# A change to a kernel

A Trainium2 kernel in raw Bass. Each change is traced through the code before it is run; then its result is given, and at the end why.

## The inputs

From the reference program:

~~~python
D_MODEL = 1024
BATCH = 1
SEQ = 1024
DEPTH = 1
HEAD_DIM = 64
GDN_HEADS = 6
GDN_DIM = GDN_HEADS * HEAD_DIM
GDN_CONV = 4
GDN_CHUNK = 64
NSA_HEADS = 6
NSA_KV_HEADS = 2
NSA_GROUP = NSA_HEADS // NSA_KV_HEADS
NSA_DIM = NSA_HEADS * HEAD_DIM
NSA_KV_DIM = NSA_KV_HEADS * HEAD_DIM
CMP_STRIDE = 16
CMP_LEN = 2 * CMP_STRIDE
SEL_BLOCK = 64
SEL_TOPK = 8
WINDOW = 512
Q_BLOCK = 128
CONV_CH = 256
CONV_WIDTH = 31
MIX_DIM = GDN_DIM + NSA_DIM + CONV_CH
D_FF = 2816
FFN_CONV = 3
ROPE_THETA = 10000.0
EPS = 1e-6
NEG = -1e30
FORCE = 1e4
SPLIT_SIZES = (GDN_DIM, GDN_DIM, GDN_DIM, GDN_DIM, GDN_HEADS, GDN_HEADS,
               NSA_DIM, NSA_KV_DIM, NSA_KV_DIM, NSA_KV_DIM, NSA_KV_DIM, NSA_KV_DIM, NSA_KV_DIM,
               3 * NSA_HEADS, 2 * CONV_CH)
IN_DIM = sum(SPLIT_SIZES)
kernel_name = "hybrid_gdn_nsa_conformer_block"
_drawn_inputs = setup_inputs
def setup_inputs(seed: int = 0) -> dict:
    key = jax.random.key(seed)
    ks = jax.random.split(key, 26)
    f32 = jnp.float32
    nrm = lambda k, shape, sc: jax.random.normal(k, shape, f32) * sc
    gain = lambda k, n: 1.0 + 0.05 * jax.random.normal(k, (DEPTH, n), f32)
    dt = jnp.exp(jax.random.uniform(ks[10], (DEPTH, GDN_HEADS), f32, math.log(1e-3), math.log(1e-1)))
    return {
        "x": jax.random.normal(ks[0], (BATCH, SEQ, D_MODEL), f32),
        "positions": (jnp.arange(SEQ, dtype=jnp.int32)[None, :]
                      + jax.random.randint(ks[1], (BATCH, 1), 0, SEQ, dtype=jnp.int32)),
        "norm_mix_pre": gain(ks[2], D_MODEL),
        "norm_mix_post": gain(ks[3], D_MODEL),
        "norm_ffn_pre": gain(ks[4], D_MODEL),
        "norm_ffn_post": gain(ks[5], D_MODEL),
        "w_in": nrm(ks[6], (DEPTH, D_MODEL, IN_DIM), D_MODEL ** -0.5),
        "w_out": nrm(ks[7], (DEPTH, MIX_DIM, D_MODEL), MIX_DIM ** -0.5),
        "gdn_conv_w": nrm(ks[8], (DEPTH, GDN_CONV, 3 * GDN_DIM), GDN_CONV ** -0.5),
        "gdn_a_log": jnp.log(jax.random.uniform(ks[9], (DEPTH, GDN_HEADS), f32, 1.0, 16.0)),
        "gdn_dt_bias": dt + jnp.log(-jnp.expm1(-dt)),
        "gdn_norm_g": gain(ks[11], HEAD_DIM),
        "nsa_cmp_wk": nrm(ks[12], (DEPTH, CMP_LEN, HEAD_DIM, HEAD_DIM), (CMP_LEN * HEAD_DIM) ** -0.5),
        "nsa_cmp_wv": nrm(ks[13], (DEPTH, CMP_LEN, HEAD_DIM, HEAD_DIM), (CMP_LEN * HEAD_DIM) ** -0.5),
        "nsa_cmp_pe_k": nrm(ks[14], (DEPTH, CMP_LEN, HEAD_DIM), 0.02),
        "nsa_cmp_pe_v": nrm(ks[15], (DEPTH, CMP_LEN, HEAD_DIM), 0.02),
        "cc_dw_w": nrm(ks[16], (DEPTH, CONV_WIDTH, CONV_CH), CONV_WIDTH ** -0.5),
        "cc_dw_b": nrm(ks[17], (DEPTH, CONV_CH), 0.02),
        "cc_ln_g": gain(ks[18], CONV_CH),
        "cc_ln_b": nrm(ks[19], (DEPTH, CONV_CH), 0.02),
        "ffn_w_up": nrm(ks[20], (DEPTH, D_MODEL, 2 * D_FF), D_MODEL ** -0.5),
        "ffn_conv_w": nrm(ks[21], (DEPTH, FFN_CONV, 2 * D_FF), FFN_CONV ** -0.5),
        "ffn_w_down": nrm(ks[22], (DEPTH, D_FF, D_MODEL), D_FF ** -0.5),
    }
def setup_inputs(seed=0):
    import zlib
    import numpy as np
    out = dict(_drawn_inputs(seed))
    spreads = {}
    factors = {'nsa_cmp_pe_k': 22.322, 'nsa_cmp_pe_v': 4.584, 'cc_dw_b': 3.027, 'cc_ln_b': 5.28}
    for name, (base, spread) in spreads.items():
        noise = np.random.default_rng([zlib.crc32(name.encode()), seed]).standard_normal(out[name].shape)
        drawn = base * np.exp(spread * noise) if base else spread * noise
        out[name] = __import__('jax').numpy.asarray(drawn.astype(out[name].dtype))
    for name, factor in factors.items():
        out[name] = (out[name] * factor).astype(out[name].dtype)
    return out
~~~

## The kernel

This version passes the check below. Parts that the changes do not touch are left out, as marked.

~~~python
import math
from contextlib import ExitStack
import numpy as np
import concourse.bass as bass
from concourse import mybir
F32 = mybir.dt.float32
BF16 = mybir.dt.bfloat16
I32 = mybir.dt.int32
F32R = mybir.dt.float32r
ACT = mybir.ActivationFunctionType
ALU = mybir.AluOpType
AX = mybir.AxisListType
P = 128
S = 1024
D = 1024
NT = S // P
KD = D // P
HD = 64
GH = 6
GDIM = GH * HD
CH = 64
NH = 6
# ... lines 23 to 34 left out
NF = DFF // P
# ... lines 36 to 71 left out
def bc(ap, dim, n):
    v = ap.unsqueeze(dim)
    shape = list(v.shape)
    shape[dim] = n
    return v.broadcast_to(shape)
class Count:
    def __init__(self, sem):
        self.sem, self.n = sem, 0
# ... lines 80 to 83 left out
    def settle(self, eng):
        eng.wait_ge(self.sem, self.n)
SPLIT_W = 1.0 / 64
def inv_freq():
    return (1.0 / (np.float32(THETA) ** (np.arange(0, HD, 2, dtype=np.float32) / np.float32(HD)))).astype(np.float32)
PC_GMIX, PC_GFFN, PC_GCONV, PC_CCW, PC_CCB, PC_LNG, PC_LNB, PC_GNG = 0, 8, 16, 52, 114, 116, 118, 120
# ... lines 90 to 92 left out
def gdn_prepare(t):
    steps = [("A1a", t), ("A1r", t), ("A1s", t), ("A1n", t), ("A1b", t), ("A2a", t), ("A2b", t), ("A3a", t), ("A3b", t)]
    for l in range(LEVELS):
        steps.append(("M", t, l))
        if 1 <= l < LEVELS - 1:
            steps.append(("X", t, l))
# ... lines 99 to 105 stand in the diff
    return (0, t + 1) if kind == 0 else win_blocks(t)
RANK_PARTS = 4
GROUPS = [(t, kind, kv) for t in range(NT) for kind in (1, 0) for kv in range(KV)]
def chosen(t):
    return (t + 1) * P > TOPK * SLC
def nsa_scores():
    steps = []
    for t, kind, kv in GROUPS:
        if kind == 1 and kv == 0:
            steps += [("Nq", t, 0), ("Nq", t, 1), ("Nc1", t)]
        if kind == 0 and kv == 0 and chosen(t):
            steps.append(("Nidx", t))
# ... lines 118 to 122 left out
def nsa_blocks(name):
    return [[(name, t, kind, kv, b) for b in range(*key_blocks(t, kind))] for t, kind, kv in GROUPS]
def ring(sizes, ends):
    at, places, after = 0, [], []
# ... lines 127 to 138 left out
THREADS = {
# ... lines 140 to 145 left out
    "v": sum((x + [("Nu",) + group] for x, group in zip(nsa_blocks("NV"), GROUPS)), []),
    "o": sum(([("Nc2", t), ("Nb", t, 1), ("Nc3", t), ("Nb", t, 0), ("No", t)] for t in range(NT)), []),
    "w": [("WO", c) for c in range(KD)],
    "m": [("WM", t) for t in range(3)],
    "p": [("WP", k) for k in range(WO_EARLY)],
# ... lines 151 to 165 stand in the diff
assert not any(list(left) for left in _next.values())
HT = NT // 2
LATE = {
    "n_ph": ("pcol_tp", 3),
# ... lines 170 to 229 left out
def build(nc, a, out, scratch, qkv_mid):
    ctx = ExitStack()
    with ctx:
        sem_names = {}
        def sem(name):
            if name not in sem_names:
                sem_names[name] = ctx.enter_context(nc.semaphore(name))
            return sem_names[name]
        def late(name, value=0):
            early, base = LATE[name]
            return sem(early), base + value
# ... lines 241 to 250 left out
        psum = ctx.enter_context(nc.psum_tensor("psum", [P, 8, 512], F32))
# ... lines 252 to 315 left out
        ident = small([P])
# ... lines 317 to 351 left out
        ss2, rs2 = small([GH]), small([GH])
# ... lines 353 to 400 left out
        Sbd = mix1([3, P])
# ... lines 402 to 406 left out
        vn = mix1([GH, HD])
        on = mix1([GH, HD])
        sq2 = mix1([GH, HD])
# ... lines 410 to 417 left out
        kdec = [mix2([GH, HD]) for _ in range(2)]
        nwq = [mix2([3, 4, CH])]
# ... lines 420 to 427 left out
        pt_p = [mix2r(f"pt_p{c}", [GDIM]) for c in range(2)]
        pt_q = [mix2r(f"pt_q{c}", [GDIM]) for c in range(2)]
# ... lines 430 to 432 left out
        uu = [mix2([GH, HD]) for _ in range(2)]
        nwq.append(mix2([3, 4, CH]))
        QTc = [mix2([GH, CH])]
# ... lines 436 to 505 left out
        def conf_back(pe):
            pe.wait_ge(sem("cc_nrm"), NT)
            for t in range(NT):
                for c in range(2):
                    ins = pe.transpose(x_ps[c][:, t * P:(t + 1) * P], ctok[:, t, c * P:(c + 1) * P], ident)
            ins.then_inc(sem("cc_bk"), 1)
        def conf_spread(act):
            act.wait_ge(sem("cc_ag"), NT)
            act.activation(lnr, lnag[:, :, 1], ACT.Ln, bias=eps_c).then_inc(sem("cc_rt"), 1)
            act.wait_ge(sem("cc_rt"), 1)
            act.activation(lnr, lnr, ACT.Exp, scale=-0.5).then_inc(sem("cc_rs"), 1)
        def conf_act(act):
            act.wait_ge(sem("cc_bk"), 1)
            act.wait_ge(sem("cm_done"), NU_CM)
# ... lines 520 to 532 stand in the diff
            return R.view(p_area + p_at[u], [(k1 - k0) * P])
        def s_use(t, kind, h):
            return 2 * NH * t + NH * (1 - kind) + h
        s_banks = []
        for t, kind, _ in GROUPS:
            k0, k1 = key_blocks(t, kind)
            s_banks += [(4, 5) if k1 - k0 > 4 else (4 + (len(s_banks) + g) % 2,) for g in range(GRP)]
        def s_before(u):
            return max((v for v in range(u) if set(s_banks[v]) & set(s_banks[u])), default=None)
# ... lines 542 to 549 stand in the diff
            sp.dma_start(dtb, a["gdn_dt_bias"][0].partition_broadcast(P)).then_inc(sem("gp_in"), 16)
            sp.dma_start(alog, a["gdn_a_log"][0].partition_broadcast(P)).then_inc(sem("gp_in"), 16)
        def compress_load(sp, w, dst, name):
            for kv in range(KV):
                sp.dma_start(dst[HD * kv:HD * kv + HD], a[w][0].rearrange("l d e -> d l e")).then_inc(sem(name), 16)
        def mixer_loads(sp):
# ... lines 556 to 566 left out
            sp.wait_ge(sem("vc_out"), 6)
# ... lines 568 to 638 left out
        def mixer_pool(pool):
            def I1():
                pool.wait_ge(sem("cm_done"), U_KC + 2)
                pool.memset(vcbd, 0.0).then_inc(sem("kc_zero"), 1)
                pool.memset(vn, 0.0).then_inc(sem("kc_zero"), 1)
                pool.wait_ge(sem("kc_mul"), 4)
# ... lines 645 to 649 left out
            def A1b(t):
# ... lines 651 to 657 left out
                if t >= 2:
                    pool.wait_ge(sem("b_dm"), 2 * t - 2)
                scaled(kdec[t % 2], kn, ED, t).then_inc(sem("g_kk2"), 1)
            def B1(t, c):
# ... lines 662 to 665 left out
                pool.tensor_tensor(Sbd, Sbd, bc(EGL[:, t, c], 2, P), ALU.mult).then_inc(sem("b_dec"), 1)
            def A3a(t):
                if t:
                    pool.wait_ge(sem("g_uwm"), 2 * t)
                pool.tensor_tensor(Drhs, bc(Umask, 1, GH), bc(graw[:, GH * t:GH * t + GH], 2, CH), ALU.mult).then_inc(sem("g_drhs"), 1)
                pool.wait_ge(sem("g_DT"), t + 1)
                pool.tensor_tensor(DTb, DTc, bc(beta[:, GH * t:GH * t + GH], 2, CH), ALU.mult).then_inc(sem("g_DTb"), 1)
            def XT(t, l):
                if l == 0:
                    pool.wait_ge(sem("g_LT"), t + 1)
                    pool.tensor_tensor(Tc, LTc, bc(up1, 1, GH), ALU.mult).then_inc(sem("g_T0"), 1)
                    pool.wait_ge(sem("g_T0"), t + 1)
                    pool.tensor_tensor(Tc, Tc, bc(Ic, 1, GH), ALU.add).then_inc(sem("g_Tc0"), 1)
            def Nc1(t):
                if t == 0:
                    pool.wait_ge(sem("n_pcn"), 1)
                    pool.affine_select(out=csc, in_=csc, compare_op=ALU.is_ge, fill=0.0, base=-(CLEN - 1),
                                       pattern=[[0, NH], [-STRIDE, CH]], channel_multiplier=1).then_inc(sem("n_pc0"), 1)
            def add(t, n):
                if n == 0:
                    pool.wait_ge(sem("n_ot"), t + 1)
                else:
                    pool.wait_ge(sem("n_pt"), pt_use(("Nb", t, 0)) + 1)
# ... lines 689 to 691 left out
            def Nb(t, kind):
# ... lines 693 to 701 left out
        def wo_ready(eng, c):
            if c in WO_DVE:
                eng.wait_ge(*late("wo_lv", WO_DVE.index(c) + 1))
            else:
                eng.wait_ge(*late("wo_lo", len([x for x in range(c + 1) if x not in WO_DVE])))
# ... lines 707 to 710 left out
        def mixer_act(act):
            flat = lambda x: x.rearrange("p h d -> p (h d)")
# ... lines 713 to 724 left out
            def I3():
                act.wait_ge(sem("kcT_mm"), 1)
                act.activation(kcs.rearrange("p k c -> p (k c)"), psum[:, 2, 256:256 + KV * CH], ACT.Copy).then_inc(sem("kcT_out"), 1)
            def I4():
                act.wait_ge(sem("vc_mm"), 1)
                act.wait_ge(sem("kc_zero"), 2)
                for kv, rows in enumerate(ck_rows):
                    vc = psum[rows, 3, HD:2 * HD]
                    for p in range(kv, kv + 2):
                        act.activation(vcbd[rows, p, HD * kv:HD * kv + HD], vc, ACT.Copy).then_inc(sem("vc_out"), 1)
                    act.activation(cv[rows], vc, ACT.Copy).then_inc(sem("vc_out"), 1)
            def A1a(t):
                act.wait_ge(sem("g_qk"), t + 1)
                for i in range(2):
                    act.activation(flat(sq)[:, GDIM * i:GDIM * i + GDIM], psum[:, i, 0:GDIM], ACT.Square).then_inc(sem("g_sq"), 1)
            def A1s(t):
# ... lines 741 to 743 left out
                act.activation(rs, rs, ACT.Exp, scale=-0.5).then_inc(sem("g_rs"), 1)
            def A1b(t):
                act.wait_ge(sem("g_v"), t + 1)
                act.activation(flat(vt), psum[:, 0, 0:GDIM], ACT.Copy).then_inc(sem("g_vt"), 1)
            def A2a(t):
                act.wait_ge(sem("g_t1"), t + 1)
                act.activation(kTn, psum[:, 1, 0:GDIM].rearrange("p (h c) -> p h c", h=3), ACT.Copy).then_inc(sem("g_kT"), 1)
            def A2b(t):
                act.wait_ge(sem("g_t2"), 2 * t + 2)
                act.activation(flat(qT), psum[:, 1, 0:GDIM], ACT.Copy).then_inc(sem("g_qT"), 1)
            def A3a(t):
                act.wait_ge(sem("g_D"), t + 1)
                act.activation(flat(DTc), psum[:, 0, 0:GDIM], ACT.Exp).then_inc(sem("g_DT"), 1)
            def A4(t):
                act.wait_ge(sem("g_uwm"), 2 * t + 1)
# ... lines 759 to 770 stand in the diff
                act.wait_ge(sem("c_ln"), t + 1)
                act.activation(rs2, rs2, ACT.Exp, scale=-0.5).then_inc(sem("c_rs"), 1)
            def Nq(t, kv):
                act.wait_ge(sem("n_ptm"), pt_use(("Nq", t, kv)) + 1)
                act.activation(qstk[kv].rearrange("p g c -> p (g c)"), psum[:, 6, 0:GDIM], ACT.Copy).then_inc(sem("n_pt"), 1)
            def Nc1(t):
                act.wait_ge(sem("n_csc"), t + 1)
                act.activation(flat(csc), flat(csc), ACT.Exp).then_inc(sem("n_cex"), 1)
            def Nc2(t):
                u = pt_use(("Nc2", t))
                act.wait_ge(sem("n_ptm"), u + 1)
                act.activation(ptc.rearrange("p h c -> p (h c)"), psum[:, 6, 0:GDIM], ACT.Copy).then_inc(sem("n_pt"), 1)
            def Nidx(t):
                act.wait_ge(sem("n_ptm"), pt_use(("Nidx", t)) + 1)
                act.activation(selT[0:NSLC], psum[0:NSLC, 6, 0:2 * P].rearrange("p (k c) -> p k c", k=KV), ACT.Copy).then_inc(sem("n_pt"), 1)
            def Nx(t, kind, h):
                k0, k1 = key_blocks(t, kind)
                u = s_use(t, kind, h)
                n = (k1 - k0) * P
# ... lines 790 to 802 stand in the diff
                act.activation(flat(ot)[rows], psum[LO, 7, 0:GDIM], ACT.Copy).then_inc(late("n_ou")[0], 1)
            def No(t):
                act.wait_ge(sem("n_ptm"), pt_use(("No", t)) + 1)
                tok = slice(t * P, (t + 1) * P)
                act.activation(mix[:, 3:6, tok], psum[:, 6, 0:GDIM].rearrange("p (h c) -> p h c", h=3), ACT.Copy).then_inc(sem("n_pt"), 1)
            def WO(c):
                act.wait_ge(*late(f"wo_st{c % 2}", 16 * (c // 2 + 1)))
# ... lines 810 to 816 stand in the diff
                    act.wait_ge(sem("c_m"), 2 * NT)
                    act.wait_ge(*late("n_cv", NT))
                act.activation(wo_p[c], wo_st[c % 2], ACT.Copy, scale=1.0 - SPLIT_W).then_inc(late("wo_hi")[0], 1)
            def WM(t):
                if t:
                    act.wait_ge(sem("c_m"), 2 * NT)
                else:
                    act.wait_ge(sem("n_ptm"), pt_use(("Nq", NT - 1, 1)) + 1)
                mix_split_hi(act, t)
            run(dict(I0=I0, I2=I2, I3=I3, I4=I4, WO=WO, WM=WM, A1a=A1a, A1s=A1s, A1b=A1b, A2a=A2a, A2b=A2b, A3a=A3a, A4=A4, C1=C1, C1s=C1s, Nq=Nq, Nc1=Nc1, Nc2=Nc2,
                     Nidx=Nidx, Nx=Nx, NT=NT_, Nu=Nu, No=No))
        def mixer_dve(v):
            flat = lambda x: x.rearrange("p h d -> p (h d)")
# ... lines 830 to 835 left out
            def I1():
                v.wait_ge(sem("kc_mm"), 1)
                v.wait_ge(sem("kc_zero"), 2)
                for tab, dst in ((cos_t, ck_cos), (sin_t, ck_sin)):
                    for rows in ck_rows:
                        v.tensor_tensor(dst[rows].rearrange("p (c d) -> p c d", d=32), psum[rows, 3, 0:HD].rearrange("p (c d) -> p c d", d=32),
                                        bc(tab[rows, NT], 1, 2), ALU.mult).then_inc(sem("kc_mul"), 1)
            def I2():
                v.wait_ge(*late("kc_hi", 1))
                v.scalar_tensor_tensor(out=kct[:, 1], in0=kct[:, 0], scalar=1.0 - 1.0 / SPLIT_W, in1=ck, op0=ALU.mult, op1=ALU.add)\
# ... lines 846 to 849 left out
            def A1n(t):
                v.wait_ge(sem("g_rs"), t + 1)
                v.scalar_tensor_tensor(out=qn, in0=psum[:, 0, 0:GDIM].rearrange("p (h d) -> p h d", h=GH), scalar=HD ** -0.5,
                                       in1=bc(rs[:, 0:GH], 2, HD), op0=ALU.mult, op1=ALU.mult).then_inc(sem("g_n"), 1)
                v.tensor_tensor(kn, psum[:, 1, 0:GDIM].rearrange("p (h d) -> p h d", h=GH), bc(rs[:, GH:], 2, HD), ALU.mult)\
                    .then_inc(sem("g_n"), 1)
            def A2b(t):
                v.wait_ge(sem("g_t2"), 2 * t + 2)
                v.tensor_copy(nwq[t % 2][:, :, 1:3].rearrange("p h c d -> p h (c d)"), psum[:, 0, 0:GDIM].rearrange("p (h c) -> p h c", h=3)).then_inc(sem("g_qgT"), 1)
            def A3a(t):
                v.wait_ge(sem("g_DTb"), t + 1)
                v.wait_ge(sem("g_kk"), t + 1)
                v.tensor_tensor(flat(LTc), psum[:, 1, 0:GDIM], flat(DTb), ALU.mult).then_inc(sem("g_LT"), 1)
# ... lines 863 to 869 stand in the diff
                v.tensor_tensor(MIc, psum[:, 0, 0:GDIM].rearrange("p (h c) -> p h c", h=GH), bc(nm[:, l], 1, GH), ALU.mult)\
                    .then_inc(sem("g_MIc"), 1)
                if l == 0:
                    v.wait_ge(sem("g_MIc"), LEVELS * t + 1)
                    v.tensor_tensor(Xc, MIc, bc(Ic, 1, GH), ALU.add).then_inc(sem("g_X"), 1)
            def X(t, l):
                v.wait_ge(sem("g_Xm"), 4 * t + l)
                v.wait_ge(sem("g_X"), 5 * t + l)
                v.tensor_tensor(flat(Xc), psum[:, 1, 0:GDIM], flat(Xc), ALU.add).then_inc(sem("g_X"), 1)
            def XT(t, l):
# ... lines 880 to 884 left out
                v.tensor_tensor(Tc, psum[:, 0, 0:GDIM].rearrange("p (h c) -> p h c", h=GH), Tc, ALU.add).then_inc(sem("g_Tc"), 1)
            def B1(t, c):
                rows = (LO, HI)[c]
                n = 2 * t + c
# ... lines 889 to 901 stand in the diff
                v.tensor_reduce(ss2, sq2, AX.X, ALU.add).then_inc(sem("c_ss"), 1)
            def C1n(t):
# ... lines 904 to 912 stand in the diff
                    v.wait_ge(sem("vc_mm"), 1)
                for c in range(2):
                    tok = slice(t * P + c * CH, t * P + (c + 1) * CH)
                    v.scalar_tensor_tensor(out=mix[:, 0:3, tok], in0=psum[:, 2, 0:GDIM].rearrange("p (h c) -> p h c", h=3)[:, :, (HI, LO)[c]],
                                           scalar=gng, in1=zT[:, :, tok], op0=ALU.mult, op1=ALU.mult).then_inc(sem("c_m"), 1)
            gates = gate.rearrange("p t (h k) -> p t h k", k=3)
            heads = lambda ap: ap.rearrange("p (h d) -> p h d", h=NH)
            def Nc1(t):
                v.wait_ge(sem("n_cm"), t + 1)
                ps = heads(psum[:, 4, 0:GDIM])
                then(v.tensor_reduce(cmx, ps, AX.X, ALU.max))
                if t:
                    v.wait_ge(sem("n_ptm"), pt_use(("Nc2", t - 1)) + 1)
                else:
                    v.wait_ge(sem("cc_act"), 2)
                v.tensor_tensor(csc, ps, bc(cmx, 2, CH), ALU.subtract).then_inc(sem("n_csc"), 1)
            def Nc1b(t):
# ... lines 930 to 932 left out
                v.tensor_tensor(csc, csc, bc(csum, 2, CH), ALU.mult).then_inc(sem("n_pcn"), 1)
            def Nc3(t):
# ... lines 935 to 937 left out
                v.tensor_tensor(otmp, heads(psum[:, 7, 0:GDIM]), bc(gates[:, t, :, 0], 2, HD), ALU.mult).then_inc(sem("n_ot"), 1)
            def Nr(t, kv, part):
# ... lines 940 to 955 left out
                else:
                    then(v.tensor_tensor(cmpg, cmpg, cmpe, ALU.add))
                    then(v.tensor_reduce(rank, cmpg, AX.X, ALU.add))
                    if kv == 0 and i4:
                        v.wait_ge(sem("n_ptm"), pt_use(("Nidx", t - 1)) + 1)
                    v.tensor_scalar(selb[:, kv], rank, float(TOPK), NEG, ALU.is_ge, ALU.mult).then_inc(sem("n_sel"), 1)
            def Ns(t, kind, h):
                k0, k1 = key_blocks(t, kind)
                u = s_use(t, kind, h)
                n = (k1 - k0) * P
# ... lines 966 to 968 left out
            def Nb(t, kind):
                v.wait_ge(sem("n_exp"), s_use(t, kind, NH - 1) + 1)
                then(v.reciprocal(coef, psums[:, NH * kind:NH * kind + NH]))
                then(v.tensor_tensor(coef, coef, gates[:, t, :, 1 + kind], ALU.mult))
                v.wait_ge(sem("n_ptm"), pt_use(("Nb", t, kind)) + 1)
                if kind and t:
                    v.wait_ge(sem("n_ptm"), pt_use(("No", t - 1)) + 1)
                elif kind == 0:
                    v.wait_ge(sem("n_acc"), 2 * t + 1)
                grouped = lambda ap: ap.rearrange("p (k g) d -> p k g d", k=KV)
                v.tensor_tensor(grouped(oacc if kind else otmp), psum[:, 6, 0:GDIM].rearrange("p (g k d) -> p k g d", g=GRP, k=KV),
# ... lines 980 to 988 stand in the diff
                    v.tensor_tensor(wo_q[c], wo_st[c % 2], wo_p[c], ALU.subtract).then_inc(late("wo_lv")[0], 1)
            def WM(t):
                mix_split_lo(v, t)
            run(dict(WO=WO, WM=WM, I1=I1, I2=I2, C2=C2, A1r=A1r, A1n=A1n, A2b=A2b, A3a=A3a, A3b=A3b, M=M, X=X, XT=XT, B1=B1, B2=B2, C1r=C1r,
                     C1n=C1n, Nc1=Nc1, Nc1b=Nc1b, Nc3=Nc3, Nr=Nr, Ns=Ns, NT=NT_, Nb=Nb))
        def mixer_pe(pe):
# ... lines 995 to 1001 left out
            def compress(cat, w, col, load, done):
                pe.wait_ge(sem(load), 32)
                for l in range(CLEN):
                    for rows, out_rows in zip((LO, HI), ck_rows):
# ... lines 1006 to 1008 left out
                ins.then_inc(sem(done), 1)
# ... lines 1010 to 1012 left out
            def I2():
                pe.wait_ge(*late("kc_lo", 1))
                pe.wait_ge(sem("gp_exp"), 6)
                pe.transpose(psum[:, 2, 256:256 + KV * CH], kctf, ident).then_inc(sem("kcT_mm"), 1)
            def I3():
                pe.wait_ge(sem("kc_mul"), 4)
# ... lines 1019 to 1023 left out
            flat = lambda x: x.rearrange("p h d -> p (h d)")
# ... lines 1025 to 1060 left out
            def per_chunk(out, lhs, rhs, start=True):
                for h in range(GH):
                    for rows in (LO, HI):
                        ins = pe.matmul(out[rows, h * CH:(h + 1) * CH], lhs[rows, h], rhs[rows, h], start=start, stop=True,
                                        skip_group_check=True)
                return ins
            def A3a(t):
# ... lines 1068 to 1071 left out
                pe.matmul(o, SL, Drhs, start=False, stop=True, skip_group_check=True).then_inc(sem("g_D"), 1)
# ... lines 1073 to 1077 left out
            def M(t, l):
                if l == 0:
                    pe.wait_ge(sem("g_QTc"), t + 1)
# ... lines 1081 to 1085 left out
                per_chunk(psum[:, 0, :], LTc, Xc if l else bc(Ic, 1, GH)).then_inc(sem("g_M"), 1)
# ... lines 1087 to 1102 left out
            def B1(t, c):
                n = 2 * t + c
                rows = (LO, HI)[c]
                pe.wait_ge(sem("g_uw"), 2 * t + 2)
                if n:
                    pe.wait_ge(sem("b_S"), 2 * n)
                else:
                    pe.wait_ge(sem("gp_exp"), 6)
                    pe.wait_ge(sem("kc_mul"), 4)
                    pe.wait_ge(sem("kcT_out"), 1)
                    pe.wait_ge(sem("vc_out"), 6)
# ... lines 1114 to 1140 stand in the diff
                u = pt_use(step)
                if u:
                    pe.wait_ge(sem("n_pt"), u)
            def Nq(t, kv):
                pt_free(("Nq", t, kv))
# ... lines 1146 to 1148 left out
                for g in range(GRP):
                    ins = pe.transpose(psum[:, 6, g * P:(g + 1) * P], qsf[t][:, GRP * kv + g], ident)
                ins.then_inc(sem("n_ptm"), 1)
            def Nc1(t):
                pe.wait_ge(sem("n_pt"), pt_use(("Nq", t, 1)) + 1)
                if t:
                    pe.wait_ge(sem("n_exp"), 2 * NH * t)
                else:
                    pe.wait_ge(sem("kcT_out"), 1)
                o = psum[:, 4, 0:GDIM].rearrange("p (h c) -> p h c", h=NH)
# ... lines 1159 to 1162 left out
            def Nc2(t):
# ... lines 1164 to 1167 left out
                ins.then_inc(sem("n_ptm"), 1)
            def Nc3(t):
                u = pt_use(("Nc2", t))
                pe.wait_ge(sem("n_pt"), u + 1)
# ... lines 1172 to 1177 left out
            def Nidx(t):
# ... lines 1179 to 1182 left out
                ins.then_inc(sem("n_ptm"), 1)
            def Ns(t, kind, h):
                k0, k1 = key_blocks(t, kind)
# ... lines 1186 to 1189 left out
                elif s_before(u) is not None:
                    pe.wait_ge(sem("n_exp"), s_before(u) + 1)
                if kind == 0 and h == 0 and t >= 4:
                    pe.wait_ge(sem("n_pt"), pt_use(("Nidx", t)) + 1)
                for c0 in range(k0, k1, 4):
                    c1 = min(c0 + 4, k1)
                    bank = s_banks[u][(c0 - k0) // 4]
                    o = psum[:, bank, 0:(c1 - c0) * P]
                    last = c1 == k1
                    sel = kind == 0 and t >= 4
                    far_c = kind == 1 and t >= WINDOW // P and c0 == k0
                    ins = pe.matmul(o, qstk[kv][:, g], kT[:, KV * kind + kv, c0 * P:c1 * P], start=True, stop=True, skip_group_check=True)
                    cs = min(c1, t)
                    if sel and cs > c0:
                        pe.matmul(o[:, 0:(cs - c0) * P], selT[:, kv], blk_of[:, c0 * P:cs * P], start=False, stop=True, skip_group_check=True)
                    if far_c:
                        ins = pe.matmul(o[:, 0:P], identb, far, start=False, stop=True, skip_group_check=True)
                    if last:
                        ins = pe.matmul(o[:, (c1 - c0 - 1) * P:], identb, causal, start=False, stop=True, skip_group_check=True)
# ... lines 1209 to 1229 stand in the diff
                if b == k0:
                    if (kind, kv) == (0, 0):
                        pe.wait_ge(sem("n_ot"), t + 1)
                    elif n:
                        pe.wait_ge(*late("n_ou", n))
                own_v = slice(HD * kv, HD * (kv + 1))
                for w, p in ((v_p[:, b, kind], pt_p[x % 2]), (v_q[kind][:, b], pt_q[x % 2])):
                    ins = pe.matmul(psum[LO, 7, 0:GDIM], w[:, own_v], p, start=b == k0 and p is pt_p[x % 2], stop=True, skip_group_check=True)
                if b == k1 - 1:
                    ins.then_inc(sem("n_om"), 1)
            def Nb(t, kind):
                pt_free(("Nb", t, kind))
                pe.wait_ge(*late("n_ou", GROUPS.index((t, kind, 1)) + 1))
                for g in range(GRP):
                    ins = pe.transpose(psum[:, 6, g * P:(g + 1) * P], ot[:, g], ident)
                ins.then_inc(sem("n_ptm"), 1)
            def No(t):
                pt_free(("No", t))
# ... lines 1248 to 1250 left out
                ins.then_inc(sem("n_ptm"), 1)
# ... lines 1252 to 1255 left out
            run(dict(WP=WP, I0=I0, I1=I1, I2=I2, I3=I3, A1a=A1a, A1b=A1b, A2a=A2a, A2b=A2b, A3a=A3a, A3b=A3b, M=M, X=X, XT=XT, A4=A4, B1=B1, B2=B2, B3=B3,
                     C2=C2, Nq=Nq, Nc1=Nc1, Nc2=Nc2, Nc3=Nc3, Nidx=Nidx, Ns=Ns, NT=NT_, NV=NV, Nb=Nb, No=No))
        def mix_split_hi(act, t):
            act.wait_ge(sem("c_m"), 2 * t + 2)
            act.wait_ge(sem("n_pt"), pt_use(("No", t)) + 1)
# ... lines 1261 to 1263 left out
            act.activation(mix_p[mixp_of(t)], mix[:, :, t * P:(t + 1) * P], ACT.Copy, scale=SPLIT_W).then_inc(sem("mx_hi"), 1)
# ... lines 1265 to 1290 left out
        def wout_loads(sp):
            sp.wait_ge(sem("g_v"), NT)
            sp.wait_ge(sem("n_ptm"), pt_use(("Nq", NT - 1, 1)) + 1)
# ... lines 1294 to 1297 left out
            sp.wait_ge(sem("n_sm"), 2 * NH * NT)
            sp.wait_ge(sem("n_ptm"), pt_use(("No", NT - 1)) + 1)
            sp.wait_ge(sem("b_S"), 4 * NT)
# ... lines 1301 to 1315 left out
        def wout_act(act):
            def W1(t):
# ... lines 1318 to 1321 left out
                act.activation(wrs[:, t:t + 1], wss[:, t:t + 1], ACT.Ln, bias=eps_w, scale=1.0 / D).then_inc(late("w_ln")[0], 1)
                act.wait_ge(*late("w_ln", t + 1))
                act.activation(wrs[:, t:t + 1], wrs[:, t:t + 1], ACT.Exp, scale=-0.5).then_inc(late("w_rs")[0], 1)
            def WN(t):
                act.wait_ge(*late("x1", t + 1))
                act.activation(hn2[t % 3], x1[t % 2], ACT.Square, accum_out=wss[:, NT + t:NT + t + 1]).then_inc(late("v_sq")[0], 1)
                act.wait_ge(*late("v_sq", t + 1))
                act.activation(wrs[:, NT + t:NT + t + 1], wss[:, NT + t:NT + t + 1], ACT.Ln, bias=eps_c, scale=1.0 / D).then_inc(late("v_ln")[0], 1)
                act.wait_ge(*late("v_ln", t + 1))
                act.activation(wrs[:, NT + t:NT + t + 1], wrs[:, NT + t:NT + t + 1], ACT.Exp, scale=-0.5).then_inc(late("v_rs")[0], 1)
# ... lines 1332 to 1368 left out
        def wout_pe(pe):
# ... lines 1370 to 1386 left out
            for t in range(2, NT - 2):
                before = KD - 1 if t == 2 else 2
# ... lines 1389 to 1415 left out
        def up_split_hi(act, u):
# ... lines 1417 to 1419 left out
            act.activation(up_p[up_slot(u)], up_st[up_slot(u)], ACT.Copy, scale=1.0 - SPLIT_W).then_inc(late("up_hi")[0], 1)
# ... lines 1421 to 1430 left out
        def up_act(act):
            for s in range(2):
                act.wait_ge(sem(f"x1_st{s}"), 16 * NT // 2)
            for u in range(NU):
# ... lines 1435 to 1438 left out
                act.activation(up_y(u), up_ps[j % 2][:, g], ACT.Copy, scale=tap(2, u)).then_inc(late("up_tap")[0], 1)
# ... lines 1440 to 1613 left out
        def down_pe(pe):
# ... lines 1615 to 1627 left out
            for m in range(2):
                k0 = NF * m
# ... lines 1630 to 1654 left out
        def piece_load(sp, n):
            kind, c = PIECES[n]
            st, _ = piece(n)
# ... lines 1658 to 1764 left out
        def _(sp):
# ... lines 1766 to 1808 left out
        def _(pool):
# ... lines 1810 to 1864 left out
        def _(act):
# ... lines 1866 to 1885 left out
            for i in range(U_KC):
# ... lines 1887 to 1893 left out
                elif i < U_Z:
# ... lines 1895 to 1898 left out
                    act.activation(y_qkv[c % 3], ps, ACT.Copy,
                                   scale=pcol[:, PC_GCONV + 27 + c:PC_GCONV + 28 + c]).then_inc(sem("tap0"), 1)
# ... lines 1901 to 1908 left out
            for t in range(NT):
                act.wait_ge(sem("tm_done"), t + 1)
                act.activation(v_p[:, t], tm_bank("KV", t).rearrange("p (w c) -> p w c", w=4)[:, 1:4:2, :], ACT.Copy,
                               scale=(1.0 / SPLIT_W - 1.0) / SPLIT_W).then_inc(sem("tm_act"), 1)
# ... lines 1913 to 1951 left out
        def _(v):
# ... lines 1953 to 2100 left out
        def _(pe):
# ... lines 2102 to 2185 left out
~~~

## The check

Each version is built for the chip and then run in the instruction-level simulator with its race detector on. The run must end, and the outputs must be finite and agree with the reference within bounds. A version can fail by a data race, a semaphore race, a deadlock, NaN or inf, wrong values, a read of memory that it has not written, or a refusal by the build. The simulator fills memory that was never written with NaN and refuses most reads of bytes that still belong to an earlier tile.

## Change 1, to the kernel above

~~~diff
--- before.py
+++ after.py
@@ -99,7 +99,7 @@
         steps.append(("XT", t, l))
     return steps + [("A4", t)]
 def gdn_scan(t):
-    return [("B1", t, 0), ("B2", t, 0), ("B1", t, 1), ("B2", t, 1), ("B3", t), ("C1", t), ("C1r", t), ("C1s", t), ("C1n", t), ("C2", t)]
+    return [(s, t, c) for c in range(2) for s in ("B1", "B3", "C1", "B2")] + [("C1r", t), ("C1s", t), ("C1n", t), ("C2", t)]
 def win_blocks(t):
     return max(0, t - WINDOW // P), t + 1
 def key_blocks(t, kind):
@@ -151,15 +151,15 @@
 }
 ORDER = (
     "gsgggiisgiisgssssssgstssgssssgsstssggsvvstsssgsssrvgvsgoisgosossggsstssgsvvtggvvstssgosssvvstggosssg"
-    "stsgvsssssgvrtggcsvggvosogogctssgsrvvtggsvtsssggvvvctsssgocgtsssgovvtgsstssgsgovtvssgvtsssvvtggvssco"
-    "gsotcsccggvtsssvvtsgstvssgvvtcsgstcggvtcvsgvovgtcggstssgvrvtssggoctgvcgvvtgcscsocgcgtssgscvvtggtsvgo"
-    "oggvvstgstsgsgscgsgrrrvtgsgvvgtgcsgvtcsggrcsgvrvrstggsrstcgsvvsrtggscsvrtggvsscvostgtggvvgsstggssvtg"
-    "vsstggssccogvvcsgtcgtsgcssvgggcsvvosoggocstgcvrrrtggrctgvgsstgvrvsrtsggrstvgvstrsggvtsvtgrvsvtggtvsc"
-    "vtcgvssvcostggtvgstsvtgvstsvgcvcstgsgocvvsggostggctsgvvtvsgsgscoggcsotsgcrrrvvtggsctcsvgrtvggtvstgrs"
-    "vtvcggvrstgvsctgrvtsvtgsvvvrstsgctgssorgvtggcsvtsgvtcvvgstsvgtgcsvtgsovvtggstssgcvvgvgostsggossgsccg"
-    "gscotsgvrtggrvvrgstggrtvgsstgrrcvvtscgtsvcvtgvgtgsgcvtvrggstgscvvrtrggtcvtsvtvcggsoccvvctcgstggssvtv"
-    "gostvvggstsgmvvtggstssgcvvtggostvvgosoctsvtsgvvtgtsvtcvtvwctsvctvvtwvtvtcvwtvtvtvtcwcccppccvvwwvopmp"
-    "mwwop"
+    "stsgvsssssgvrtggcsvggvosogogcctssgsrvvtggsvtsssggvvvctsssgoccgtsssgovvtgsstssgsgovtvssgvtsssvvtggvss"
+    "cogsotcsccggvtsssvvtsgstvssgvvtcsgstcggvtcvsgvovgtccggstssgvrvtssggoctgvccgvvtgcscsocgcgtssgscvvtggt"
+    "svgooggvvstgstsgsgscgsgrrrvtgsgvvgtgcsgvtccsggrcsgvrvrstggsrstccgsvvsrtggscsvrtggvsscvostgtggvvgsstg"
+    "gssvtgvsstggssccogvvcsgtcgtsgcssvgggccsvvosoggocstgccvrrrtggrctgvgsstgvrvsrtsggrstvgvstrsggvtsvtgrvs"
+    "vtggtvscvtcgvssvcostggtvgstsvtgvstsvgcvcstgsgocvvsggostggcctsgvvtvsgsgscoggccsotsgcrrrvvtggsctcsvgrt"
+    "vggtvstgrsvtvcggvrstgvsctgrvtsvtgsvvvrstsgctgssorgvtggcsvtsgvtccvvgstsvgtgcsvtgsovvtggstssgccvvgvgos"
+    "tsggossgsccggscotsgvrtggrvvrgstggrtvgsstgrrcvvtscgtsvcvtgvgtgsgcvtvrggstgsccvvrtrggtcvtsvtvccggsoccv"
+    "vctcgstggssvtvgostvvggstsgmvvtggstssgcvvtggostvvgosoctsvtsgvvtgtsvtcvtvwcctsvctvvtwvtvtccvwtvtvtvtcw"
+    "cccppccvvwwvopmpmwwop"
 )
 _next = {name: iter(steps) for name, steps in THREADS.items()}
 MIX = [next(_next[name]) for name in ORDER]
@@ -520,13 +520,18 @@
             for c in range(2):
                 act.activation(cact[:, c], x_ps[c], ACT.Silu, scale=pcol[:, PC_LNG + c:PC_LNG + c + 1],
                                bias=pcol[:, PC_LNB + c:PC_LNB + c + 1]).then_inc(sem("cc_act"), 1)
-        nsa_pt = [s for s in MIX if s[0] in ("Nq", "Nc2", "Nidx", "NT", "Nb", "No")]
+        nsa_nt = [s for s in MIX if s[0] == "NT"]
+        nsa_pt = [s for s in MIX if s[0] in ("Nq", "Nc2", "Nidx", "Nb", "No") or s in nsa_nt[::2]]
+        nsa_p3 = nsa_nt[1::2]
         def pt_use(step):
             return nsa_pt.index(step)
-        nsa_nt = [s for s in MIX if s[0] == "NT"]
-        nt_alt = [s for s in nsa_nt[-NT:] if nsa_pt[pt_use(s) - 1] in nsa_nt[-NT:]][::2]
-        def nt_bank(step):
-            return 4 if step in nt_alt else 6
+        def nt_at(step):
+            if step in nsa_p3:
+                return 3, sem("n_p3m"), sem("n_p3"), nsa_p3.index(step)
+            return 6, sem("n_ptm"), sem("n_pt"), pt_use(step)
+        def nt_turned(eng, step):
+            _, turned, _, u = nt_at(step)
+            eng.wait_ge(turned, u + 1)
         def probs(u):
             t, kind, _ = GROUPS[u // GRP]
             k0, k1 = key_blocks(t, kind)
@@ -542,8 +547,7 @@
         def s_psum(u, n):
             return psum[:, s_banks[u][0]:s_banks[u][-1] + 1, :].rearrange("p a b -> p (a b)")[:, 0:n]
         LO, HI = slice(0, CH), slice(CH, P)
-        O_AT = ((HI, 2), (LO, 3))
-        D_AT = (((LO, 3), (HI, 3)), ((LO, 2), (HI, 3)))
+        O_AT = (HI, LO)
         def qkv_back(sp, t):
             sp.dma_start(qkt[t % 2], qkv_mid.rearrange("c p s -> p c s")[:, :, t * P:(t + 1) * P]).then_inc(late(f"qk_in{t % 2}")[0], 16)
         def gate_loads(sp):
@@ -759,12 +763,14 @@
                 act.activation(flat(uu[t % 2]), psum[:, 0, 0:GDIM], ACT.Copy).then_inc(sem("g_uw"), 1)
                 act.wait_ge(sem("g_uwm"), 2 * t + 2)
                 act.activation(nwq[t % 2][:, :, 0:4:3], psum[:, 1, 0:GDIM].rearrange("p (h c d) -> p h c d", h=3, c=2), ACT.Copy, scale=-1.0).then_inc(sem("g_uw"), 1)
-            def C1(t):
-                act.wait_ge(sem("b_o"), t + 1)
+            def C1(t, c):
+                act.wait_ge(sem("b_o"), 2 * t + c + 1)
                 if t:
                     act.wait_ge(sem("c_ss"), t)
-                for rows, bank in O_AT:
-                    act.activation(flat(sq2)[rows], psum[rows, bank, 0:GDIM], ACT.Square).then_inc(sem("c_sq"), 1)
+                    act.wait_ge(sem("c_tp"), t)
+                rows = O_AT[c]
+                act.activation(flat(on)[rows], psum[rows, 2, 0:GDIM], ACT.Copy).then_inc(sem("c_oc"), 1)
+                act.activation(flat(sq2)[rows], psum[rows, 2, 0:GDIM], ACT.Square).then_inc(sem("c_sq"), 1)
             def C1s(t):
                 act.wait_ge(sem("c_ss"), t + 1)
                 act.activation(rs2, ss2, ACT.Ln, bias=eps_c, scale=1.0 / HD).then_inc(sem("c_ln"), 1)
@@ -790,13 +796,13 @@
                 act.wait_ge(sem("n_mx"), u + 1)
                 if p_after[u] is not None:
                     t_, kind_, kv_ = GROUPS[p_after[u] // GRP]
-                    act.wait_ge(sem("n_ptm"), pt_use(("NT", t_, kind_, kv_, key_blocks(t_, kind_)[1] - 1)) + 1)
+                    nt_turned(act, ("NT", t_, kind_, kv_, key_blocks(t_, kind_)[1] - 1))
                 act.activation(probs(u), s_psum(u, n), ACT.Exp,
                                bias=nmx[:, u % 2:u % 2 + 1], accum_out=psums[:, NH * kind + h:NH * kind + h + 1]).then_inc(sem("n_exp"), 1)
             def NT_(*of):
                 x = nsa_nt.index(("NT",) + of)
-                act.wait_ge(sem("n_ptm"), pt_use(("NT",) + of) + 1)
-                act.activation(pt_p[x % 2], psum[:, nt_bank(("NT",) + of), 0:GDIM], ACT.Copy, scale=SPLIT_W).then_inc(late("n_ph")[0], 1)
+                nt_turned(act, ("NT",) + of)
+                act.activation(pt_p[x % 2], psum[:, nt_at(("NT",) + of)[0], 0:GDIM], ACT.Copy, scale=SPLIT_W).then_inc(late("n_ph")[0], 1)
             def Nu(t, kind, kv):
                 rows = (LO, HI)[kv]
                 act.wait_ge(sem("n_om"), GROUPS.index((t, kind, kv)) + 1)
@@ -810,7 +816,7 @@
                 if c == 2:
                     act.wait_ge(sem("n_sm"), 2 * NH * NT)
                 if c == 3:
-                    act.wait_ge(sem("n_ptm"), pt_use(nsa_nt[-1]) + 1)
+                    nt_turned(act, nsa_nt[-1])
                 if c == 6:
                     act.wait_ge(sem("b_S"), 4 * NT)
                 if c == 7:
@@ -863,7 +869,7 @@
             def A3b(t):
                 v.wait_ge(sem("g_qk2"), t + 1)
                 if t >= 2:
-                    v.wait_ge(sem("b_o"), t - 1)
+                    v.wait_ge(sem("b_o"), 2 * t - 2)
                 v.tensor_tensor(flat(QTc[t % 2]), psum[:, 0, 0:GDIM], flat(DTb), ALU.mult).then_inc(sem("g_QTc"), 1)
             def M(t, l):
                 v.wait_ge(sem("g_M"), LEVELS * t + l + 1)
@@ -889,13 +895,13 @@
                 v.wait_ge(sem("b_vm"), n + 1)
                 if n == 0:
                     v.wait_ge(sem("kcT_mm"), 1)
-                v.tensor_tensor(flat(vn)[rows], psum[rows, 2 + c, 0:GDIM], flat(uu[t % 2])[rows], ALU.add).then_inc(sem("b_vn"), 1)
+                v.tensor_tensor(flat(vn)[rows], psum[rows, 2, 0:GDIM], flat(uu[t % 2])[rows], ALU.add).then_inc(sem("b_vn"), 1)
             def B2(t, c):
                 n = 2 * t + c
                 v.wait_ge(sem("b_dm"), n + 1)
                 v.wait_ge(sem("b_dec"), n + 1)
-                for rows, bank in D_AT[c]:
-                    v.tensor_tensor(Sbd[rows, :, rows], Sbd[rows, :, rows], psum[rows, bank, 0:3 * CH].rearrange("p (h c) -> p h c", h=3),
+                for rows in (LO, HI):
+                    v.tensor_tensor(Sbd[rows, :, rows], Sbd[rows, :, rows], psum[rows, 2, 0:3 * CH].rearrange("p (h c) -> p h c", h=3),
                                     ALU.add).then_inc(sem("b_S"), 1)
             def C1r(t):
                 v.wait_ge(sem("c_sq"), 2 * t + 2)
@@ -904,9 +910,8 @@
                 v.wait_ge(sem("c_rs"), t + 1)
                 if t == 0:
                     v.wait_ge(sem("vcbd_in"), 32)
-                for rows, bank in O_AT:
-                    v.tensor_tensor(on[rows], psum[rows, bank, 0:GDIM].rearrange("p (h d) -> p h d", h=GH), bc(rs2[rows], 2, HD), ALU.mult)\
-                        .then_inc(sem("c_on"), 1)
+                v.wait_ge(sem("c_oc"), 2 * t + 2)
+                v.tensor_tensor(on, on, bc(rs2, 2, HD), ALU.mult).then_inc(sem("c_on"), 1)
             def C2(t):
                 v.wait_ge(sem("c_tp"), t + 1)
                 if t == 0:
@@ -980,9 +985,10 @@
                                 grouped(bc(coef, 2, HD)), ALU.mult).then_inc(sem("n_pt"), 1)
             def NT_(*of):
                 x = nsa_nt.index(("NT",) + of)
+                bank, _, done, _ = nt_at(("NT",) + of)
                 v.wait_ge(*late("n_ph", x + 1))
-                v.scalar_tensor_tensor(out=pt_q[x % 2], in0=pt_p[x % 2], scalar=1.0 - 1.0 / SPLIT_W, in1=psum[:, nt_bank(("NT",) + of), 0:GDIM],
-                                       op0=ALU.mult, op1=ALU.add).then_inc(sem("n_pt"), 1)
+                v.scalar_tensor_tensor(out=pt_q[x % 2], in0=pt_p[x % 2], scalar=1.0 - 1.0 / SPLIT_W, in1=psum[:, bank, 0:GDIM],
+                                       op0=ALU.mult, op1=ALU.add).then_inc(done, 1)
             def WO(c):
                 if c in WO_DVE:
                     v.wait_ge(*late("wo_hi", c + 1))
@@ -1114,27 +1120,27 @@
                 if c == 0 and t:
                     pe.wait_ge(sem("c_m"), 2 * t)
                 for p in range(3):
-                    ins = pe.matmul(psum[:, 2 + c, p * P:(p + 1) * P], nwq[t % 2][:, p, 2 * c:2 * c + 2].rearrange("p a d -> p (a d)"), Sbd[:, p],
+                    ins = pe.matmul(psum[:, 2, p * P:(p + 1) * P], nwq[t % 2][:, p, 2 * c:2 * c + 2].rearrange("p a d -> p (a d)"), Sbd[:, p],
                                     start=p == 0, stop=True, skip_group_check=True)
                 ins.then_inc(sem("b_vm"), 1)
             def B2(t, c):
                 rows = (LO, HI)[c]
+                pe.wait_ge(sem("c_oc"), 2 * t + c + 1)
+                pe.wait_ge(sem("c_sq"), 2 * t + c + 1)
+                for h in range(GH):
+                    ins = pe.matmul(psum[(LO, HI)[h % 2], 2, h // 2 * CH:(h // 2 + 1) * CH], kdec[t % 2][rows, h], vn[rows, h],
+                                    start=h < 2, stop=True, skip_group_check=True)
+                ins.then_inc(sem("b_dm"), 1)
+            def B3(t, c):
+                rows = (LO, HI)[c]
+                pe.wait_ge(sem("g_QTc"), t + 1)
                 pe.wait_ge(sem("b_vn"), 2 * t + c + 1)
                 for h in range(GH):
-                    out_rows, bank = D_AT[c][h % 2]
-                    ins = pe.matmul(psum[out_rows, bank, h // 2 * CH:(h // 2 + 1) * CH], kdec[t % 2][rows, h], vn[rows, h],
-                                    start=h < 2, stop=True, skip_group_check=True)
-                ins.then_inc(sem("b_dm"), 1)
-            def B3(t):
-                pe.wait_ge(sem("g_QTc"), t + 1)
-                pe.wait_ge(sem("b_S"), 4 * t + 4)
-                for h in range(GH):
-                    for rows, (out_rows, bank) in zip((LO, HI), O_AT):
-                        ins = pe.matmul(psum[out_rows, bank, h * CH:(h + 1) * CH], QTc[t % 2][rows, h], vn[rows, h], start=False, stop=True,
-                                        skip_group_check=True)
+                    ins = pe.matmul(psum[O_AT[c], 2, h * CH:(h + 1) * CH], QTc[t % 2][rows, h], vn[rows, h], start=False, stop=True,
+                                    skip_group_check=True)
                 ins.then_inc(sem("b_o"), 1)
             def C2(t):
-                pe.wait_ge(sem("c_on"), 2 * t + 2)
+                pe.wait_ge(sem("c_on"), t + 1)
                 pe.wait_ge(sem("b_S"), 4 * t + 4)
                 blocks(2, flat(on), "c_tp")
             def pt_free(step):
@@ -1209,21 +1215,21 @@
                 ins.then_inc(sem("n_sm"), 1)
             def NT_(t, kind, kv, b):
                 step = ("NT", t, kind, kv, b)
-                before = nsa_pt[pt_use(step) - 1] if pt_use(step) else None
-                if step in nt_alt:
-                    pe.wait_ge(sem("n_exp"), 2 * NH * NT)
-                if before in nsa_nt[-NT:] and nt_bank(before) != nt_bank(step):
-                    pe.wait_ge(sem("n_pt"), pt_use(step) - 1)
-                else:
-                    pt_free(step)
+                bank, turned, done, n = nt_at(step)
+                if step == nsa_nt[1]:
+                    pe.wait_ge(sem("kc_mul"), 4)
+                    pe.wait_ge(sem("vc_out"), 6)
+                if n:
+                    pe.wait_ge(done, n)
                 u = s_use(t, kind, GRP * kv)
                 pe.wait_ge(sem("n_exp"), u + GRP)
                 k0, _ = key_blocks(t, kind)
                 for g in range(GRP):
-                    ins = pe.transpose(psum[:, nt_bank(step), g * P:(g + 1) * P], probs(u + g)[:, (b - k0) * P:(b - k0 + 1) * P], ident)
-                ins.then_inc(sem("n_ptm"), 1)
+                    ins = pe.transpose(psum[:, bank, g * P:(g + 1) * P], probs(u + g)[:, (b - k0) * P:(b - k0 + 1) * P], ident)
+                ins.then_inc(turned, 1)
             def NV(t, kind, kv, b):
-                pe.wait_ge(sem("n_pt"), pt_use(("NT", t, kind, kv, b)) + 1)
+                _, _, done, u = nt_at(("NT", t, kind, kv, b))
+                pe.wait_ge(done, u + 1)
                 x = nsa_nt.index(("NT", t, kind, kv, b))
                 n = GROUPS.index((t, kind, kv))
                 k0, k1 = key_blocks(t, kind)
~~~

### Trace

1. Hunks, in order.
 - `gdn_scan`: per chunk B1, B3, C1, B2, then C1r, C1s, C1n, C2.
 - `ORDER`: the second string onward changes by added `c` letters. The first string is context, unchanged.
 - Helpers: `nsa_pt` keeps the even NT steps. `nsa_p3 = nsa_nt[1::2]` goes to bank 3 with new semaphores `n_p3m` and `n_p3`.
 - `O_AT` becomes (HI, LO) and `D_AT` is dropped.
 - ACT: `C1(t, c)` copies to `on` and squares to `sq2`, with new semaphore `c_oc`. `Nx`, `NT_` and `WO` use `nt_turned`.
 - DVE: `A3b` bound is `2 * t - 2`. B1 and B2 read bank 2. C1n works in place on `on`. NT_ increments `done`.
 - PE: B1, B2 and B3 all use bank 2. C2 waits `c_on` t+1. NT_ has new waits at `nsa_nt[1]`. NV waits `done`.

2. Bank 2 arithmetic, chunk 0. B1 writes 128 partitions × 384 columns with `start=p == 0`. `nwq` slots 0:2 give -w in LO and q in HI. DVE B1 reads LO and increments `b_vn`. PE B3(t,0) waits `b_vn` 2t+1, so it does not meet that read, and adds into HI with `start=False`. The Trainium skill's PSUM page says a matmul without `first_mm` adds where the written bit is set, and B1 set it on those columns. For chunk 1, slots 2:4 put q in LO and -w in HI, which matches `O_AT[1]` = LO.

3. Does B2's start on bank 2 destroy the output too early? B2 has `start=h < 2`, which clears the bank's bits on the quadrants it writes and overwrites columns. PE first waits `c_oc` and `c_sq` at 2t+c+1. ACT C1 issues exactly one of each per (t,c), after `b_o` 2t+c+1, so both reads have finished. `b_vn` is already covered by B3 earlier on PE. The next B1 has `b_S` 2n: DVE B2 issues two per chunk, so n=1 needs 2 and n=2 needs 4. C2 transposes into bank 2 after `b_S` 4t+4, and B1(t+1,0) waits `c_m` 2t+2. These counts agree.

4. `QTc` reuse: B3(t-2) increments `b_o` to 2t-2 in all, matching `A3b`'s new bound at t=2 (2) and t=7 (12). `c_on` is now one increment per t, and C2 waits t+1.

5. Is `on` written too early at t=0? C1n's wait `vcbd_in` 32 guarded its write of `on`, whereas ACT C1(0,0) now writes `on[HI]` with no such wait. The aliasing that wait protects is in left-out lines. PE's Nc3(0) (third `o`, first string) precedes B1(0,0) (first `c`, second string), and a wait there would order ACT through `b_o`; Nc3's remaining lines are not printed. This stays open and the verdict does not rest on it. For t>0, `c_tp` t covers `on` and `c_ss` t covers `sq2`.

6. The bank 3 transposes. Bank 3 held the compressed keys and values: DVE I1 reads `psum[rows, 3, 0:HD]`, ACT I4 reads `psum[rows, 3, HD:2 * HD]`. The new lines are `if step == nsa_nt[1]: pe.wait_ge(sem("kc_mul"), 4); pe.wait_ge(sem("vc_out"), 6)`. Who supplies `vc_out`, and when? Only ACT I4 is printed as incrementing it: per kv two copies into `vcbd` plus one into `cv`, so 3 × 2 = 6. It reaches 6 only once I4 has run in full.

7. Where does I4 sit relative to the second NT? The unchanged first string begins `gsgggiisgiisgssssssgstssgssssgsstssggsvvstsssgsssrvgvsgoisgoso`. Letters `i` occur five times in all: four near the start and the fifth in `goisgo`. Letters `t` before that fifth `i`: one in `gstss`, one in `gsstss`, one in `svvsts`. So three NT steps precede it.

8. Is `t` really NT, and is the fifth `i` really I4, since part of THREADS is left out?
 - `v` is printed as NV blocks followed by Nu for each group. The first `vv` is NV(0,1,0,0), Nu(0,1,0), which needs NT(0,1,0,0) earlier. Before it only g, s, i and t occur; g is prepare and s is scores, so `t` carries the NT steps. The first two are (0,1,0,0) and (0,1,1,0).
 - Five init steps I0 to I4 fit five `i`. The third `s` is Nc1(0), after four `i`. PE Nc1(0) waits `kcT_out` 1 from ACT I3, which waits `kcT_mm` from PE I2, which waits `kc_lo`, behind DVE I2's `kc_hi` wait and I1's products. ACT Nc1(0) waits `n_csc`, so I3 as fifth `i` would already have hung the passing code. I3 and the steps leading to it are therefore among the first four, leaving I4 fifth.

9. Walk the queues at the second `t`, x = 1.
 - PE: `nt_at` gives bank 3, `n_p3m`, `n_p3`, n = 0. `kc_mul` 4 is met. PE then stops at `vc_out` ≥ 6, before any transpose, so `n_p3m` remains 0.
 - ACT: in its order NT_ for x = 1 comes before I4. `nt_turned` makes it wait `n_p3m` ≥ 1. ACT blocks there and never reaches I4, so `vc_out` remains 0.
 - The cycle is PE NT[1] → ACT I4 → ACT NT_[1] → PE NT[1].

10. Can anything break the cycle? The Trainium skill's PSUM page calls the ScalarE queue strict FIFO, so I4 cannot pass NT_[1]; a wait on PE likewise holds what follows it. I4's own waits (`vc_mm`, `kc_zero` 2) do not matter, since it is not reached. The older `vc_out` wait in B1(0,0) was harmless, because the first `c` is in the second string, after the fifth `i`. NT[1] comes earlier than that.

11. Remaining places. In `WO`, `nt_turned(act, nsa_nt[-1])` picks whichever bank the last NT used. `Nx` waits the right `turned` count for a reused probability slot. NV waits the matching `done` count. Within bank 3, PE waits `n_p3` n before reuse, incremented by DVE after its read; DVE follows ACT through `n_ph`. These add no earlier fault.

12. Weighing. The scan's move into one bank counts out correctly. The early write of `on` is only open. The circular wait is certain on every schedule and is met near the start, before any GDN scan step. The forecast is a deadlock: PE's second NSA transpose waiting on `vc_out` while ACT waits on `n_p3m` ahead of I4.

Verdict before the run: it deadlocks (chance of passing: 4 in 100).

### Result

The version deadlocked.

~~~text
DeadlockException: Deadlock detected!
simulate(): machine quiescent with 32 timeline(s) still parked — deadlock:
  core 0 I-1761: parked on SemWait { wait: SyncWait { sync_type: semaphore, id: 213, ant_name: Some("n_p3m"), wait_mode: sem_ge_imm, wait_value: Some(1), wait_reg: None }, receive_overhead_ns: 8 }
  core 0 I-278: parked on SemWait { wait: SyncWait { sync_type: semaphore, id: 124, ant_name: Some("vc_out"), wait_mode: sem_ge_imm, wait_value: Some(6), wait_reg: None }, receive_overhead_ns: 0 }
  core 0 I-3902: parked on SemWait { wait: SyncWait { sync_type: semaphore, id: 211, ant_name: Some("pcol_tp"), wait_mode: sem_ge_imm, wait_value: Some(5), wait_reg: None }, receive_overhead_ns: 7 }
[cut]
~~~

## Trying a fix

Step 9 found this cycle. I-1761's `n_p3m` ≥ 1 fits ACT's `NT_[1]`; I-278's `vc_out` ≥ 6 fits PE's `step == nsa_nt[1]`; I-3902's `pcol_tp` ≥ 5 is DVE's `n_ph`, 3 + 2. The list is cut. Step 5's open write of `on` likely needs `C1n`'s guard earlier.

~~~diff
--- before.py
+++ after.py
@@ -522,6 +522,6 @@
                                bias=pcol[:, PC_LNB + c:PC_LNB + c + 1]).then_inc(sem("cc_act"), 1)
         nsa_nt = [s for s in MIX if s[0] == "NT"]
-        nsa_pt = [s for s in MIX if s[0] in ("Nq", "Nc2", "Nidx", "Nb", "No") or s in nsa_nt[::2]]
-        nsa_p3 = nsa_nt[1::2]
+        nsa_p3 = nsa_nt[3::2]
+        nsa_pt = [s for s in MIX if s[0] in ("Nq", "Nc2", "Nidx", "NT", "Nb", "No") and s not in nsa_p3]
         def pt_use(step):
             return nsa_pt.index(step)
@@ -769,4 +769,6 @@
                     act.wait_ge(sem("c_ss"), t)
                     act.wait_ge(sem("c_tp"), t)
+                else:
+                    act.wait_ge(sem("vcbd_in"), 32)
                 rows = O_AT[c]
                 act.activation(flat(on)[rows], psum[rows, 2, 0:GDIM], ACT.Copy).then_inc(sem("c_oc"), 1)
@@ -1217,5 +1219,5 @@
                 step = ("NT", t, kind, kv, b)
                 bank, turned, done, n = nt_at(step)
-                if step == nsa_nt[1]:
+                if step == nsa_p3[0]:
                     pe.wait_ge(sem("kc_mul"), 4)
                     pe.wait_ge(sem("vc_out"), 6)
~~~

Three `t` letters precede the fifth `i`, so `nsa_nt[3]` is the first transpose behind I4; it opens bank 3 under the same two waits, and `nsa_nt[1]` joins bank 6's counts, which `pt_use` recomputes. Later steps still alternate. The `vcbd_in` wait adds no increment and `C1n` already needed it. Left-out users of bank 3, or left-out waits on `c_on` or `b_o`, could still hold a second fault. Chance of passing: 80 in 100.

The patched version passed the check.

The pass confirms that starting bank 3 at `nsa_nt[3]` cures the cycle in the simulator; the patched version was not run on a chip. `nsa_nt[1]` goes back to bank 6, giving up that early alternation. The try's reading of I-278 as PE's wait is not established: SP's `sp.wait_ge(sem("vc_out"), 6)` matches too, and the low I-278 is likely SP's. The `vcbd_in` guard guesses at left-out aliasing; untested alone, it may be surplus order.

## Why change 1 failed

The rule is that a step must not wait for an increment that its producer has queued behind an instruction which itself waits, directly or through other engines, on that step or on what is queued behind it. Here the cycle comes from the code's waits and from the order of `ORDER`. Before the change the wait for `vc_out` that PE made in B1(0,0) was safe, because the first `c` follows the fifth `i`.

A chip would hang too (not run): the Trainium skill's PSUM page calls ScalarE's queue strict FIFO.

The trace in hindsight. The forecast was right, and steps 7 to 9 decided it. The message prints ACT's wait and shows `vc_out` short of 6, but does not identify PE's own wait, which is read from the code.

Step 8 inferred the `t` and `i` threads because part of `THREADS` is left out; the result supports that reading. Step 5's doubt, whether ACT's early write of `on` is ordered with `vcbd_in`, is not settled by the deadlock. The patched version adds a wait there and passes, which does not show that the wait was needed.

To carry over. When a step in a software-ordered kernel gains a wait on another engine's increment, find that producer's place in its own queue. Then check that neither the producer nor an earlier instruction there waits, directly or through other engines, on the step being held or on what is queued behind it.
